# Startup order of the first macaron FFN: input and weight loads, high/low splits, and the PE transposes of the input row blocks

A Trainium2 kernel in raw Bass, reviewed for correctness before it was run.

## The reference

~~~python
import math
import jax, jax.numpy as jnp
from jax import lax
import numpy as np
D_MODEL = 1024
BATCH = 1
SEQ = 512
DEPTH = 1
MEM_LEN = 256
ATT_W = D_MODEL // 2
ATT_HD = 64
ATT_HEADS = ATT_W // ATT_HD
DILATED = ((128, 1), (512, 4), (2048, 16))
BLK = 128
ML_W = D_MODEL // 2
ML_HEADS = 4
ML_HD = ML_W // ML_HEADS
CHUNK = 128
CONV_K = 4
MIX_W = ATT_W + ML_W
SPLITS = [ATT_W, 2 * ATT_W, 3 * ATT_W, 3 * ATT_W + 2 * ML_W, 3 * ATT_W + 3 * ML_W, 3 * ATT_W + 4 * ML_W]
W_IN = 3 * ATT_W + 4 * ML_W + 2 * ML_HEADS
XA_HEADS = 4
XA_HD = D_MODEL // XA_HEADS
D_FF = ((8 * D_MODEL // 3 + 255) // 256) * 256
REL_BUCKETS = 32
REL_MAX_DIST = 2048
ALPHA = (2 * DEPTH) ** 0.25
BETA = (8 * DEPTH) ** -0.25
LN_EPS = 1e-5
NEG = -1e30
kernel_name = 'hymba_dilated_mlstm_macaron_deepnorm'
def layer_norm(x, g, b):
    xf = x.astype(jnp.float32)
    mu = jnp.mean(xf, -1, keepdims=True)
    var = jnp.mean(jnp.square(xf - mu), -1, keepdims=True)
    y = (xf - mu) * lax.rsqrt(var + LN_EPS)
    return (y * g.astype(jnp.float32) + b.astype(jnp.float32)).astype(x.dtype)
def swiglu(x, w_gate, w_up, w_down):
    return (jax.nn.silu(x @ w_gate) * (x @ w_up)) @ w_down
def t5_bucket(dist):
    exact = REL_BUCKETS // 2
    df = jnp.maximum(dist, 1).astype(jnp.float32)
    large = exact + (jnp.log(df / exact) / math.log(REL_MAX_DIST / exact) * (REL_BUCKETS - exact)).astype(jnp.int32)
    large = jnp.minimum(large, REL_BUCKETS - 1)
    return jnp.where(dist < exact, dist, large)
def band_offsets():
    qi = jnp.arange(BLK)[:, None]
    ki = jnp.arange(2 * BLK)[None, :]
    return qi + BLK - ki, ki
def branch_bias(rel_table, dilation, n_keys):
    off, _ = band_offsets()
    bucket = t5_bucket(dilation * jnp.clip(off, 0, n_keys))
    return jnp.transpose(rel_table.astype(jnp.float32)[bucket], (2, 0, 1))
def banded_attention(q, k, v, bias, n_keys):
    B, H, R, M, E = q.shape
    nb = M // BLK
    blocks = lambda t: t.reshape(B, H, R, nb, BLK, E)
    shift = lambda t: jnp.concatenate([jnp.zeros_like(t[:, :, :, :1]), t[:, :, :, :-1]], axis=3)
    qb, kb, vb = blocks(q), blocks(k), blocks(v)
    kk = jnp.concatenate([shift(kb), kb], axis=4)
    vv = jnp.concatenate([shift(vb), vb], axis=4)
    logits = jnp.einsum('bhrnqe,bhrnke->bhrnqk', qb, kk).astype(jnp.float32) * (ATT_HD ** -0.5)
    logits = logits + bias[:, None, None]
    off, ki = band_offsets()
    band = (off >= 0) & (off <= n_keys)
    valid = band[None] & ((jnp.arange(nb)[:, None, None] > 0) | (ki[None] >= BLK))
    logits = jnp.where(valid, logits, NEG)
    mx = jnp.max(logits, -1, keepdims=True)
    p = jnp.exp(logits - mx)
    s = jnp.sum(p, -1)
    o = jnp.einsum('bhrnqk,bhrnke->bhrnqe', p, vv) / s[..., None]
    lse = mx[..., 0] + jnp.log(s)
    return o.reshape(B, H, R, M, E), lse.reshape(B, H, R, M)
def dilated_branch(q, k, v, rel_table, window, dilation):
    B, H, S, E = q.shape
    span = dilation * BLK
    s_pad = -(-S // span) * span
    m_len = s_pad // dilation
    n_keys = window // dilation
    def fold(t):
        t = jnp.pad(t, ((0, 0), (0, 0), (0, s_pad - S), (0, 0)))
        return t.reshape(B, H, m_len, dilation, E).transpose(0, 1, 3, 2, 4)
    o, lse = banded_attention(fold(q), fold(k), fold(v), branch_bias(rel_table, dilation, n_keys), n_keys)
    o = o.transpose(0, 1, 3, 2, 4).reshape(B, H, s_pad, E)[:, :, :S]
    lse = lse.transpose(0, 1, 3, 2).reshape(B, H, s_pad)[:, :, :S]
    return o, lse
def dilated_attention(q, k, v, rel_table):
    outs, lses = [], []
    for window, dilation in DILATED:
        o, l = dilated_branch(q, k, v, rel_table, window, dilation)
        outs.append(o)
        lses.append(l)
    wts = jax.nn.softmax(jnp.stack(lses, 0), axis=0)
    return jnp.sum(wts[..., None] * jnp.stack(outs, 0), 0)
def causal_conv(x, w, b):
    S = x.shape[1]
    xp = jnp.pad(x, ((0, 0), (CONV_K - 1, 0), (0, 0)))
    y = b
    for j in range(CONV_K):
        y = y + xp[:, j:j + S] * w[j]
    return y
def mlstm(q, k, v, ig, fg):
    B, H, S, E = q.shape
    nc = S // CHUNK
    ch = lambda t: t.reshape(B, H, nc, CHUNK, E)
    q, k, v = ch(q), ch(k) * (E ** -0.5), ch(v)
    ig = ig.astype(jnp.float32).reshape(B, H, nc, CHUNK)
    logf = jax.nn.log_sigmoid(fg.astype(jnp.float32)).reshape(B, H, nc, CHUNK)
    b = jnp.cumsum(logf, -1)
    g = b[..., -1]
    a = g[..., None] - b + ig
    m_loc = jnp.max(a, -1)
    wa = jnp.exp(a - m_loc[..., None])
    c_loc = jnp.einsum('bhcl,bhcld,bhcle->bhcde', wa, v, k)
    n_loc = jnp.einsum('bhcl,bhcle->bhce', wa, k)
    def step(carry, inp):
        c, n, m = carry
        g_c, cl, nl, ml = inp
        m_new = jnp.maximum(g_c + m, ml)
        sp = jnp.exp(g_c + m - m_new)
        sl = jnp.exp(ml - m_new)
        c_new = sp[..., None, None] * c + sl[..., None, None] * cl
        n_new = sp[..., None] * n + sl[..., None] * nl
        return (c_new, n_new, m_new), (c, n, m)
    init = (jnp.zeros((B, H, E, E), jnp.float32), jnp.zeros((B, H, E), jnp.float32), jnp.zeros((B, H), jnp.float32))
    mv = lambda t: jnp.moveaxis(t, 2, 0)
    _, (c_prev, n_prev, m_prev) = lax.scan(step, init, (mv(g), mv(c_loc), mv(n_loc), mv(m_loc)))
    c_prev = jnp.moveaxis(c_prev, 0, 2)
    n_prev = jnp.moveaxis(n_prev, 0, 2)
    m_prev = jnp.moveaxis(m_prev, 0, 2)
    causal = jnp.tril(jnp.ones((CHUNK, CHUNK), bool))
    d_log = jnp.where(causal, b[..., :, None] - b[..., None, :] + ig[..., None, :], -jnp.inf)
    e_log = b + m_prev[..., None]
    m_t = jnp.maximum(e_log, jnp.max(d_log, -1))
    d_w = jnp.exp(d_log - m_t[..., None])
    e_w = jnp.exp(e_log - m_t)
    s_qk = jnp.einsum('bhcte,bhcse->bhcts', q, k) * d_w
    num = e_w[..., None] * jnp.einsum('bhcde,bhcte->bhctd', c_prev, q) + jnp.einsum('bhcts,bhcsd->bhctd', s_qk, v)
    den = e_w * jnp.einsum('bhce,bhcte->bhct', n_prev, q) + jnp.sum(s_qk, -1)
    h = num / jnp.maximum(jnp.abs(den), jnp.exp(-m_t))[..., None]
    return h.reshape(B, H, S, E)
def head_norm(h, g, n_heads):
    B, S, W = h.shape
    hf = h.astype(jnp.float32).reshape(B, S, n_heads, W // n_heads)
    mu = jnp.mean(hf, -1, keepdims=True)
    var = jnp.mean(jnp.square(hf - mu), -1, keepdims=True)
    y = ((hf - mu) * lax.rsqrt(var + LN_EPS)).reshape(B, S, W)
    return y * g.astype(jnp.float32)
def hybrid_mixer(x, w_in, conv_w, conv_b, ig_b, fg_b, ml_g, w_out, rel_table):
    B, S, _ = x.shape
    proj = x @ w_in
    qa, ka, va, qk_m, vm, om, gates = jnp.split(proj, SPLITS, axis=-1)
    heads = lambda t, h: t.reshape(B, S, h, -1).transpose(0, 2, 1, 3)
    att = dilated_attention(heads(qa, ATT_HEADS), heads(ka, ATT_HEADS), heads(va, ATT_HEADS), rel_table)
    att = att.transpose(0, 2, 1, 3).reshape(B, S, ATT_W).astype(x.dtype)
    qk_m = jax.nn.silu(causal_conv(qk_m, conv_w, conv_b))
    qm, km = jnp.split(qk_m, 2, axis=-1)
    ig = (gates[..., :ML_HEADS] + ig_b).transpose(0, 2, 1)
    fg = (gates[..., ML_HEADS:] + fg_b).transpose(0, 2, 1)
    h = mlstm(heads(qm, ML_HEADS), heads(km, ML_HEADS), heads(vm, ML_HEADS), ig, fg)
    h = h.transpose(0, 2, 1, 3).reshape(B, S, ML_W)
    h = jax.nn.sigmoid(om.astype(jnp.float32)) * h
    h = head_norm(h, ml_g, ML_HEADS).astype(x.dtype)
    return jnp.concatenate([att, h], axis=-1) @ w_out
def memory_attention(x, mem, wq, wkv, wo):
    B, S, _ = x.shape
    L = mem.shape[1]
    q = (x @ wq).reshape(B, S, XA_HEADS, XA_HD)
    kv = (mem @ wkv).reshape(B, L, 2, XA_HEADS, XA_HD)
    k, v = kv[:, :, 0], kv[:, :, 1]
    logits = jnp.einsum('bshe,bmhe->bhsm', q, k).astype(jnp.float32) * (XA_HD ** -0.5)
    p = jax.nn.softmax(logits, axis=-1)
    o = jnp.einsum('bhsm,bmhe->bshe', p, v).reshape(B, S, D_MODEL).astype(x.dtype)
    return o @ wo
def setup_inputs(seed: int = 0) -> dict:
    key = jax.random.key(seed)
    ks = jax.random.split(key, 20)
    f32 = jnp.float32
    nrm = lambda k, shape, scale: jax.random.normal(k, shape, f32) * scale
    return {
        'x': nrm(ks[0], (BATCH, SEQ, D_MODEL), 1.0),
        'mem': nrm(ks[1], (BATCH, MEM_LEN, D_MODEL), 1.0),
        'rel_bias': nrm(ks[2], (REL_BUCKETS, ATT_HEADS), 0.1),
        'ln_g': 1.0 + nrm(ks[3], (DEPTH, 4, D_MODEL), 0.02),
        'ln_b': nrm(ks[4], (DEPTH, 4, D_MODEL), 0.02),
        'ffn_w_gate': nrm(ks[5], (DEPTH, 2, D_MODEL, D_FF), D_MODEL ** -0.5),
        'ffn_w_up': nrm(ks[6], (DEPTH, 2, D_MODEL, D_FF), D_MODEL ** -0.5),
        'ffn_w_down': nrm(ks[7], (DEPTH, 2, D_FF, D_MODEL), BETA * D_FF ** -0.5),
        'w_in': nrm(ks[8], (DEPTH, D_MODEL, W_IN), D_MODEL ** -0.5),
        'conv_w': nrm(ks[9], (DEPTH, CONV_K, 2 * ML_W), CONV_K ** -0.5),
        'conv_b': nrm(ks[10], (DEPTH, 2 * ML_W), 0.02),
        'ig_bias': nrm(ks[11], (DEPTH, ML_HEADS), 0.1),
        'fg_bias': jnp.linspace(3.0, 6.0, ML_HEADS, dtype=f32)[None] + nrm(ks[12], (DEPTH, ML_HEADS), 0.1),
        'ml_norm_g': 1.0 + nrm(ks[13], (DEPTH, ML_W), 0.02),
        'w_out': nrm(ks[14], (DEPTH, MIX_W, D_MODEL), BETA * MIX_W ** -0.5),
        'xq_w': nrm(ks[15], (DEPTH, D_MODEL, D_MODEL), D_MODEL ** -0.5),
        'xkv_w': nrm(ks[16], (DEPTH, D_MODEL, 2 * D_MODEL), D_MODEL ** -0.5),
        'xo_w': nrm(ks[17], (DEPTH, D_MODEL, D_MODEL), BETA * D_MODEL ** -0.5),
    }
def reference(x, mem, rel_bias, ln_g, ln_b, ffn_w_gate, ffn_w_up, ffn_w_down, w_in, conv_w, conv_b,
              ig_bias, fg_bias, ml_norm_g, w_out, xq_w, xkv_w, xo_w):
    for l in range(DEPTH):
        x = layer_norm(ALPHA * x + 0.5 * swiglu(x, ffn_w_gate[l, 0], ffn_w_up[l, 0], ffn_w_down[l, 0]), ln_g[l, 0], ln_b[l, 0])
        x = layer_norm(ALPHA * x + hybrid_mixer(x, w_in[l], conv_w[l], conv_b[l], ig_bias[l], fg_bias[l],
                                                ml_norm_g[l], w_out[l], rel_bias), ln_g[l, 1], ln_b[l, 1])
        x = layer_norm(ALPHA * x + memory_attention(x, mem, xq_w[l], xkv_w[l], xo_w[l]), ln_g[l, 2], ln_b[l, 2])
        x = layer_norm(ALPHA * x + 0.5 * swiglu(x, ffn_w_gate[l, 1], ffn_w_up[l, 1], ffn_w_down[l, 1]), ln_g[l, 3], ln_b[l, 3])
    return x
_drawn_inputs = setup_inputs
def setup_inputs(seed=0):
    import zlib
    import numpy as np
    out = dict(_drawn_inputs(seed))
    spreads = {}
    factors = {'rel_bias': 8.0, 'conv_b': 8.0, 'ig_bias': 8.0, 'ml_norm_g': 8.0}
    for name, (base, spread) in spreads.items():
        noise = np.random.default_rng([zlib.crc32(name.encode()), seed]).standard_normal(out[name].shape)
        drawn = base * np.exp(spread * noise) if base else spread * noise
        out[name] = __import__('jax').numpy.asarray(drawn.astype(out[name].dtype))
    for name, factor in factors.items():
        out[name] = (out[name] * factor).astype(out[name].dtype)
    return out
~~~

## The kernel before

This version passed the check below.

Parts that the change does not touch are left out, as marked.

~~~python
import math
from contextlib import ExitStack
import concourse.bass as bass
from concourse import mybir
F32 = mybir.dt.float32
F32R = mybir.dt.float32r
ALU = mybir.AluOpType
ACT = mybir.ActivationFunctionType
AXX = mybir.AxisListType.X
P = 128
LN_EPS = 1e-5
ALPHA = 2 ** 0.25
RAW = 3
SPL = 6
AHEAD = 4
TAIL = 4
PTS = 5
def lin(const, per, i):
    return const if i is None else const + i * per
class Steps:
    def __init__(self, eng, sem):
        self.eng, self.sem, self.base, self.k = eng, sem, 0, 0
# ... lines 23 to 34 left out
def macaron_layer(nc, x, mem, rel_bias, ln_g, ln_b, w_gate, w_up, w_down, w_in, conv_w, conv_b,
                  ig_bias, fg_bias, ml_g, w_out, xq_w, xkv_w, xo_w, onehot, lnm, bias_rows, out):
    S, D = x.shape[1], x.shape[2]
    FF = w_gate.shape[3]
    KT = D // P
    NB = S // P
    MB = mem.shape[1] // P
    FT = FF // P
    AH = rel_bias.shape[1]
    AW = D // 2
    HD = AW // AH
    PAIRS = AH // 2
    MH = ig_bias.shape[1]
    MW = D // 2
    XH = 4
    XSCALE = (D // XH) ** -0.5
    CK = conv_w.shape[1]
    DIST = onehot.shape[1]
    NA = AH * NB
    NX = XH * NB
    assert (S, D, MB, MW // MH, KT, HD, CK) == (512, 1024, 2, P, 8, 64, 4)
    assert FT % 3 == 1 and (FT - TAIL) % SPL == 0 and SPL == 2 * RAW
    U_VA = 3 * FT
    U_QK = U_VA + 4
    U_C0 = U_QK + 2 * PAIRS
    U_VM = U_C0 + 2
    U_C1 = U_VM + 4
    U_OM = U_C1 + 2
    U_C2 = U_OM + 4
    U_XK = U_C2 + 4
    U_WO = U_XK + KT
    U_XV = U_WO + KT
    U_XQ = U_XV + KT
    U_XO = U_XQ + KT
    U_F2 = U_XO + KT
    U_END = U_F2 + 3 * FT
    U_FFN = [0, U_F2]
    SPLIT_STEPS = [9, 10, 12, 13]
    DOWN = [(2 * FT, FT, 0), (U_WO, KT, FT), (U_XO, KT, FT + KT), (U_F2 + 2 * FT, FT, FT + 2 * KT)]
    U_CONV = [U_C0, U_C0 + 1, U_C1, U_C1 + 1, U_C2, U_C2 + 1, U_C2 + 2, U_C2 + 3]
    G_QK = NB
    G_C0 = G_QK + 2 * PAIRS
    G_VM = G_C0 + 2
    G_C1 = G_VM + NB
    G_OM = G_C1 + 2
    G_C2 = G_OM + NB
    G_CONV = [G_C0, G_C0 + 1, G_C1, G_C1 + 1, G_C2, G_C2 + 1, G_C2 + 2, G_C2 + 3]
    ctx = ExitStack()
    with ctx:
        KB = 1024
        start = -(-nc.sbuf_base // 64) * 64
        size = (nc.sbuf_usable_end - start) // 64 * 64 - 64
        ctx.enter_context(nc.sbuf_tensor("slab", [P, (size + start - nc.sbuf_base) // 4], F32))
# ... lines 88 to 143 left out
        XTF = [0, ar + 121 * KB // 2]
# ... lines 145 to 155 left out
        pt = [at(f"pt{s}", [P, S], ar + (64 + 2 * s) * KB) for s in range(PTS)]
        ob = [at(f"ob{s}", [P, NB, P], ar + (74 + 2 * s if s < 2 else 52 + 2 * s) * KB) for s in range(MH)]
        ew = [at(f"ew{s}", [P, S], ar + (78 + 2 * s) * KB) for s in range(2)]
        vx = at("vx", [P, NB, MH, P + 1], ar + 82 * KB)
# ... lines 160 to 169 left out
        ps = [ctx.enter_context(nc.psum_tensor(f"ps{b}", [P, 512], F32)) for b in range(8)]
        def sem(name):
            return ctx.enter_context(nc.semaphore(name))
# ... lines 173 to 228 left out
        em_done = sem("em_done")
        kq_done = sem("kq_done")
        st_done = sem("st_done")
        mpv_done = sem("mpv_done")
        fin1_done = sem("fin1_done")
        hvar_done = sem("hvar_done")
        hr_done = sem("hr_done")
        hn_done = sem("hn_done")
        mtr_done = sem("mtr_done")
        mhi_done = sem("mhi_done")
        mlo_done = sem("mlo_done")
        xv_ev = sem("xv_ev")
        xk_ev = sem("xk_ev")
        xq_ev = sem("xq_ev")
        xl_ready = sem("xl_ready")
        xm_done = sem("xm_done")
        xe_done = sem("xe_done")
        xp_done = sem("xp_done")
        xt_done = sem("xt_done")
        xt_ev = sem("xt_ev")
        xo_ready = sem("xo_ready")
        a_step = sem("a_step")
        v_step = sem("v_step")
        block = ctx.enter_context(nc.Block())
        @block.sync
        def _(sp):
            def cols(w, c0, i=None, per=0):
                v = w.rearrange("(k p) c -> p k c", p=P)
                return v[:, :, c0:c0 + P] if i is None else v[:, :, bass.ds(c0 + i * per, P)]
            def load(c, src, i=None, rearr=True):
                if i is not None or c >= RAW:
                    sp.wait_ge(lo_done, lin(c - RAW + 1, SPL, i))
                dst = raw[c % RAW][:, :]
                if len(src.shape) == 3:
                    dst = dst.rearrange("p (k c) -> p k c", k=src.shape[1])
                sp.dma_start(dst, src).then_inc(raw_in[c % RAW], 16)
            def ffn(n):
                u0 = U_FFN[n]
                def up_tile(j, i=None):
                    load(u0 + 2 * j, cols(w_gate[0, n], j * P, i, 3 * P), i)
                    load(u0 + 2 * j + 1, cols(w_up[0, n], j * P, i, 3 * P), i)
                for j in range(3):
                    if u0 or j:
                        up_tile(j)
                with sp.Fori(1, FT // 3) as i:
                    for j in range(3):
                        up_tile(j, i)
                up_tile(FT - 1)
                d0 = u0 + 2 * FT
                with sp.Fori(0, (FT - TAIL) // SPL) as i:
                    for j in range(SPL):
                        load(d0 + j, w_down[0, n, bass.ds(j * P + i * (SPL * P), P), :], i)
                for k in range(FT - TAIL, FT):
                    load(d0 + k, w_down[0, n, k * P:(k + 1) * P, :])
            def load_x(b):
                sp.dma_start(xn[:, b, :], x[0, b * P:(b + 1) * P, :]).then_inc(x_in[b], 16)
            load_x(0)
            load_x(1)
            load(0, cols(w_gate[0, 0], 0))
            load(1, cols(w_up[0, 0], 0))
            load_x(2)
            load_x(3)
            ffn(0)
            def rows4(u, c0):
                v = w_in[0, :, c0:c0 + 512].rearrange("(k p) c -> p k c", p=P)
                for t in range(4):
                    load(u + t, v[:, 2 * t:2 * t + 2, :])
            def conv_pair(h):
                load(U_CONV[2 * h], cols(w_in[0], 3 * AW + h * P))
                load(U_CONV[2 * h + 1], cols(w_in[0], 3 * AW + MW + h * P))
            rows4(U_VA, 2 * AW)
            for p in range(PAIRS):
                load(U_QK + 2 * p, cols(w_in[0], p * P))
                load(U_QK + 2 * p + 1, cols(w_in[0], AW + p * P))
            conv_pair(0)
            rows4(U_VM, 3 * AW + 2 * MW)
            conv_pair(1)
            rows4(U_OM, 3 * AW + 3 * MW)
            conv_pair(2)
            conv_pair(3)
            for t in range(KT):
                load(U_XK + t, cols(xkv_w[0], t * P))
            for k in range(KT):
                load(U_WO + k, w_out[0, k * P:(k + 1) * P, :])
            for k in range(KT):
                load(U_XV + k, xkv_w[0, k * P:(k + 1) * P, D:2 * D])
            for t in range(KT):
                load(U_XQ + t, cols(xq_w[0], t * P))
            for k in range(KT):
                load(U_XO + k, xo_w[0, k * P:(k + 1) * P, :])
            ffn(1)
            for b in range(NB):
                for h in range(2):
                    c = slice(h * 512, h * 512 + 512)
                    sp.wait_ge(out_ready, 2 * b + h + 1)
                    sp.dma_start(out[0, b * P:(b + 1) * P, c], xn[:, b, c]).then_inc(row_out, 16)
            sp.wait_ge(row_out, 16 * 2 * NB)
        @block.gpsimd
        def _(pool):
            nc.gpsimd.memset(ident[:, :], 0.0).then_inc(pool_step, 1)
            nc.gpsimd.memset(sel[:, :, :], 0.0).then_inc(pool_step, 1)
            pool.wait_ge(pool_step, 2)
            nc.gpsimd.affine_select(out=ident[:, :], in_=ident[:, :], compare_op=ALU.not_equal, fill=1.0,
                                    base=0, pattern=[[-1, P]], channel_multiplier=1).then_inc(pool_ok, 1)
# ... lines 333 to 372 left out
        def _(pe):
            mm = nc.tensor.matmul
            def need(u, i=None):
                pe.wait_ge(lo_done, lin(u + 1, SPL, i))
            def three(dst, lh, ll, rh, rl, start, stop):
                mm(dst, lh, rh, start=start, stop=False)
                mm(dst, lh, rl, start=False, stop=False)
                return mm(dst, ll, rh, start=False, stop=stop)
            def cols_part(u, dst, xh, xl, k0, k1, rows=slice(None), used=True):
                s = u % SPL
                for k in range(k0, k1):
                    last = three(dst, whi[s][:, k * P:(k + 1) * P], wlo[s][:, k * P:(k + 1) * P],
                                 xh[:, k, rows], xl[:, k, rows], k == 0, k == KT - 1)
                if k1 == KT and used:
                    last.then_inc(unit_used, 1)
            def transpose_rows(n, b):
                if n == 0:
                    pe.wait_ge(x_in[b], 16)
                else:
                    pe.wait_ge(ln_done, NB * (n - 1) + b + 1)
                for k in range(KT):
                    last = nc.tensor.transpose(ps[2 * b + k // 4][:, (k % 4) * P:(k % 4 + 1) * P],
                                               xn[:, b, k * P:(k + 1) * P], ident[:, :])
                last.then_inc(xtr_done, 1)
            def ffn_up(n):
                u0, xh, xl = U_FFN[n], xth[3 * n], xtl[3 * n]
                def tile(f, i=None):
                    bank = 2 * (f % 3)
                    if i is not None or n or f >= 3:
                        pe.wait_ge(h_done, lin(FT * n + f - 2, 3, i))
                    need(u0 + 2 * f, i)
                    cols_part(u0 + 2 * f, ps[bank][:, :], xh, xl, 0, KT)
                    need(u0 + 2 * f + 1, i)
                    cols_part(u0 + 2 * f + 1, ps[bank + 1][:, :], xh, xl, 0, KT)
                for half in range(2):
                    pe.wait_ge(xlo_done, NB * 3 * n + 2 * half + 2)
                    rows = slice(half * 256, half * 256 + 256)
                    for u in range(4):
                        if half == 0:
                            need(u0 + u)
                        cols_part(u0 + u, ps[u][:, rows], xh, xl, 0, KT, rows, half == 1)
                        if half == 0 and (u == 2 or n == 0 and u == 1):
                            transpose_rows(3 * n, 3 if u == 2 else 2)
                tile(2)
                if n == 0:
                    bias_rows_and_conv_columns()
                with pe.Fori(1, FT // 3) as i:
                    for f in range(3):
                        tile(f, i)
                tile(FT - 1)
            def product(n, k, b, start, stop, halves=(0, 1)):
                u0, nk, h0 = DOWN[n]
                u, s = u0 + k, (h0 + k) % SPL
                for half in halves:
                    c = slice(half * 512, half * 512 + 512)
                    last = three(ps[2 * b + half][:, :], hhi[s][:, b * P:(b + 1) * P],
                                 hlo[s][:, b * P:(b + 1) * P], whi[u % SPL][:, c], wlo[u % SPL][:, c],
                                 start, stop)
                return last
            def need_both(n, k, i=None):
                need(DOWN[n][0] + k, i)
                pe.wait_ge(hlo_done, lin(DOWN[n][2] + k + 1, SPL, i))
            def open_block(n, b, k0=0, k1=TAIL, used=False):
                for k in range(k0, k1):
                    if b == 3:
                        need_both(n, k)
                    last = product(n, k, b, k == 0, False)
                    if used:
                        last.then_inc(unit_used, 1)
            def down(n, order, first):
                nk = DOWN[n][1]
                def k_tile(k, i=None):
                    need_both(n, k, i)
                    opening = k == 0 and i is None
                    for b in order:
                        if opening:
                            first(b)
                        last = product(n, k, b, opening, False)
                    last.then_inc(unit_used, 1)
                if nk > KT:
                    for k in range(SPL):
                        k_tile(k)
                    with pe.Fori(1, (nk - TAIL) // SPL) as i:
                        for k in range(SPL):
                            k_tile(k, i)
                else:
                    for b in order:
                        first(b)
                        open_block(n, b, used=b == order[-1])
                for b in range(NB):
                    for half in range(2):
                        end = b == NB - 1 and half == 1
                        for k in range(nk - TAIL, nk):
                            if b == 0 and half == 0:
                                need_both(n, k)
                            last = product(n, k, b, False, k == nk - 1, (half,))
                            if end:
                                last.then_inc(unit_used, 1)
                        if not end:
                            last.then_inc(acc_done, 1)
                    if n < 3 and b >= 1:
                        transpose_rows(n + 1, b - 1)
            def rows_block(u0, b, dst, xh, xl):
# ... lines 476 to 512 left out
            def project(u, g, k0=0, k1=KT):
                if k0 == 0:
                    need(u)
                    pe.wait_ge(pj_ev, g if g == G_QK else g - 1)
                cols_part(u, ps[6 + g % 2][:, :], xh, xl, k0, k1)
            project(U_QK, G_QK)
# ... lines 519 to 541 left out
            def transpose_p(n):
                pe.wait_ge(p_done, n + 1)
                if n >= 2:
                    pe.wait_ge(pt_done, n - 1)
                if n >= 11 and n % 8 == 3:
                    pe.wait_ge(mt_ev, (n - 11) // 8 + 1)
                for j in range(n % NB + 1):
# ... lines 549 to 563 left out
            def transpose_o(t):
                if t < PAIRS:
                    pe.wait_ge(o_done, 2 * NB * (t + 1))
                    pe.wait_ge(pt_done, min(8 * t + 10, NA))
                else:
                    pe.wait_ge(hn_done, t - PAIRS + 1)
                if t:
                    pe.wait_ge(mt_ev, t)
                o = ob[t % 2 if t < PAIRS else t - PAIRS]
                for i in range(NB):
                    last = nc.tensor.transpose(ps[3][:, i * P:(i + 1) * P], o[:, i, :], ident[:, :])
# ... lines 575 to 582 left out
            for n in range(NA):
# ... lines 584 to 587 left out
                attention(n)
                if n % 8 == 4 and n >= 12:
                    transpose_o((n - 12) // 8)
                if n == 2:
# ... lines 592 to 602 left out
            def kq(h, j):
# ... lines 604 to 606 left out
                if s < 2:
                    pe.wait_ge(lg_done, NA)
                else:
                    pe.wait_ge(st_done, s - 1)
                mm(ps[j % 2][:, 0:S - j * P], qk[(2 * h + 1) % 4][:, j * P:(j + 1) * P],
                   qk[(2 * h) % 4][:, j * P:S], start=True, stop=True).then_inc(kq_done, 1)
            def numerators(h):
                pe.wait_ge(st_done, NB * (h + 1))
                if h == 0:
                    pe.wait_ge(pj_ev, G_VM + NB)
                    pe.wait_ge(pool_ok, 3)
                    pe.wait_ge(o_done, NA)
                else:
                    pe.wait_ge(fin1_done, h)
                for i in range(NB):
# ... lines 622 to 627 left out
            def spread_g(h):
                if h == 0:
                    pe.wait_ge(pt_done, NA)
                else:
                    pe.wait_ge(e_done, NB * h)
                mm(ps[2][:, :], sel[:, h, :], grow[:, :], start=True, stop=True).then_inc(gb_ready, 1)
            def transpose_mem(b):
                if b == 0:
                    pe.wait_ge(mem_in, 16)
                    pe.wait_ge(pj_ev, G_C2 + 4)
                else:
                    pe.wait_ge(mlo_done, b)
                for k in range(KT):
# ... lines 641 to 643 left out
            def mem_key(t):
                if t == 0:
                    pe.wait_ge(mlo_done, MB)
                elif t >= 2:
                    pe.wait_ge(xk_ev, t - 1)
                need(U_XK + t)
                cols_part(U_XK + t, ps[6 + t % 2][:, 0:MB * P], mth, mtl, 0, KT)
            for h in range(MH):
# ... lines 652 to 654 left out
                if h == 0:
                    project(U_C1, G_C1)
                elif h == 1:
                    project(U_C2, G_C2)
                elif h == 2:
                    project(U_C2 + 3, G_C2 + 3)
                else:
                    for t in range(3):
                        mem_key(t)
                kq(h, 2)
                kq(h, 3)
                if h == 0:
                    project(U_C1 + 1, G_C1 + 1)
                    rows_group(U_OM, G_OM, 0)
                elif h == 1:
                    project(U_C2 + 1, G_C2 + 1)
                elif h == 2:
                    transpose_mem(0)
                else:
                    mem_key(3)
                numerators(h)
                if h == 0:
                    for b in range(1, NB):
                        rows_group(U_OM, G_OM, b)
                elif h == 1:
                    project(U_C2 + 2, G_C2 + 2)
                elif h == 2:
                    transpose_mem(1)
            mem_key(4)
# ... lines 684 to 686 left out
            def first(b):
                if b == 3:
                    pe.wait_ge(xk_ev, KT)
                elif b == 0:
                    pe.wait_ge(st_done, NB * MH)
                elif b == 2:
                    transpose_o(KT - 1)
                    pe.wait_ge(fin1_done, MH)
                else:
                    pe.wait_ge(mt_ev, KT)
            down(1, (3, 0, 2, 1), first)
            pe.wait_ge(xlo_done, NB * 2 + 2)
            for k in range(KT):
# ... lines 700 to 703 left out
                for b in range(MB):
                    for half in range(2):
                        c = slice(half * 512, half * 512 + 512)
                        last = three(ps[2 * b + half][:, :], mth[:, k, b * P:(b + 1) * P],
                                     mtl[:, k, b * P:(b + 1) * P], whi[u % SPL][:, c], wlo[u % SPL][:, c],
                                     k == 0, k == KT - 1)
# ... lines 710 to 719 left out
            for n in range(NX + 4):
                if 2 <= n < NX + 2:
# ... lines 722 to 728 left out
                    last.then_inc(xt_done, 1)
                if n < NX - NB and n % NB == 0:
                    query(2 + n // 2, 0, 4)
                elif n == NX - NB:
                    pe.wait_ge(xq_ev, KT)
                    open_block(2, 3, 0, 1)
                if n < NX:
# ... lines 736 to 745 left out
                    last.then_inc(xl_ready, 1)
                if n >= 6 and (n - 6) % NB < 2:
                    h, c = divmod(n - 6, NB)
                    if c == 0:
# ... lines 750 to 756 left out
                if n < NX - NB:
                    if n % NB:
                        query(2 + n // 2, 4 * (n % 2), 4 * (n % 2) + 4)
                elif n > NX - NB and n < NX:
                    open_block(2, 3, n - NX + NB, n - NX + NB + 1)
                elif n == NX:
                    pe.wait_ge(xe_done, NX)
                    open_block(2, 0, 0, 2)
                elif n == NX + 1:
                    open_block(2, 0, 2, 4)
            down(2, (1, 2), lambda b: pe.wait_ge(*{1: (xt_ev, NX), 2: (mt_ev, 2 * KT)}[b]))
# ... lines 768 to 770 left out
        def _(act):
# ... lines 772 to 774 left out
            def split(c, i=None):
                if c >= U_END:
                    return
                act.wait_ge(raw_in[c % RAW], lin(16 * (c // RAW + 1), 16 * SPL // RAW, i))
                if i is not None or c >= SPL:
                    act.wait_ge(unit_used, lin(c - SPL + 1, SPL, i))
                fn(whi[c % SPL][:, :], raw[c % RAW][:, :], ACT.Copy).then_inc(hi_done, 1)
            def split_act(n, k, src, i=None):
                u0, nk, h0 = DOWN[n]
                if i is not None or k >= SPL:
                    act.wait_ge(unit_used, lin(u0 + k - SPL + 1, SPL, i))
                fn(hhi[(h0 + k) % SPL][:, :], src, ACT.Copy).then_inc(hhi_done, 1)
# ... lines 787 to 805 left out
            def ffn_up(n):
                u0 = U_FFN[n]
                act.preload_act_table_set("exp_and_others")
                def tile(f, i=None):
                    split(u0 + 2 * f + AHEAD, i)
                    act.wait_ge(unit_used, lin(u0 + 2 * f + 1, SPL, i))
                    if i is not None or n or f >= 3:
                        act.wait_ge(h_done, lin(FT * n + f - 2, 3, i))
                    fn(eg[n][f % 3][:, :], ps[2 * (f % 3)][:, :], ACT.Tanh, scale=0.5).then_inc(eg_ready, 1)
# ... lines 815 to 821 left out
                    for f in range(3):
                        tile(f, i)
                if n == 0:
                    act.wait_ge(scr_out, 16)
                for k in range(3):
                    split_h(n, k)
                tile(FT - 1)
            def ffn_down(n):
                u0 = DOWN[3 * n][0]
                act.preload_act_table_set("natural_log_exp_and_others")
                with act.Fori(0, (FT - TAIL) // SPL) as i:
                    for k in range(SPL):
                        split(u0 + k + AHEAD, i)
                        split_h(n, k + 3, i)
                split_h(n, FT - 1)
                tail(3 * n)
            def mt_down(n):
                split(DOWN[n][0] + AHEAD)
                split(DOWN[n][0] + 1 + AHEAD)
                for k in range(4, KT):
                    split_mt(n, k)
                    if k < 6:
                        split(DOWN[n][0] + k - 2 + AHEAD)
                tail(n)
            def tail(n):
                ut = DOWN[n][0] + DOWN[n][1] - TAIL
                split(ut + AHEAD)
                inv_std(n, 0)
                split(ut + AHEAD + 1)
                inv_std(n, 1)
                if n < 3:
                    x_hi(n + 1, 0)
                inv_std(n, 2)
                if n < 3:
                    x_hi(n + 1, 1)
                split(ut + AHEAD + 2)
                split(ut + AHEAD + 3)
                inv_std(n, 3)
                if n < 3:
                    x_hi(n + 1, 2)
            x_hi(0, 0)
            x_hi(0, 1)
            split(0)
            split(1)
            x_hi(0, 2)
            split(2)
            x_hi(0, 3)
            split(3)
            ffn_up(0)
            ffn_down(0)
            def evacuate(g, dst, ready, value, func=ACT.Copy, scale=1.0, bank=None):
                act.wait_ge(ready, value)
                src = ps[6 + g % 2 if bank is None else bank][:, :]
                if len(dst.shape) == 3:
                    src = src.rearrange("p (h c) -> p h c", h=dst.shape[1])
                fn(dst, src, func, scale=scale).then_inc(pj_ev, 1)
            def va_block(b):
                ready = (grp_done, b + 1) if b < 3 else (unit_used, U_VA + 4)
                evacuate(b, va[:, b, :], *ready, bank=2 * b)
            split(U_VA + 4)
            va_block(0)
            split(U_VA + 5)
            va_block(1)
            x_hi(1, 3)
            va_block(2)
            split(U_VA + 6)
            split(U_VA + 7)
            va_block(3)
            act.wait_ge(gate_mm, 1)
            fn(gates[:, :, :], ps[1][:, 0:NB * 2 * MH].rearrange("p (b c) -> p b c", b=NB), ACT.Copy)\
                .then_inc(gate_ev, 1)
            def qk_tile(t):
                evacuate(G_QK + t, qk[t % 4][:, :], unit_used, U_QK + t + 1)
            def conv_tile(t):
                if t >= 2:
                    act.wait_ge(conv_out, t - 1)
                evacuate(G_CONV[t], craw[t % 2][:, CK - 1:], unit_used, U_CONV[t] + 1)
            def conv_tanh(t):
                act.wait_ge(conv_y, t + 1)
                fn(craw[t % 2][:, CK - 1:], cy[t % 2][:, :], ACT.Tanh, scale=0.5).then_inc(conv_tanh_done, 1)
            split(U_QK + 4)
            qk_tile(0)
            act.wait_ge(fabs_done, 1)
            step.link(fn(r_e[:, :], r_e[:, :], ACT.Exp, scale=-1.0))
            fn(r_e[:, :], r_e[:, :], ACT.Ln, bias=1.0).then_inc(flog_done, 1)
            split(U_QK + 5)
            qk_tile(1)
            act.preload_act_table_set("exp_and_others")
            def exp_min():
# ... lines 911 to 928 left out
            for n in range(NA):
                if n % 4 == 0:
                    t = 1 + n // 4
                    if 2 <= t < 2 * PAIRS:
                        qk_tile(t)
                    elif t >= 2:
                        conv_tile(t - 2 * PAIRS)
                if n >= 2:
                    p_copy(n - 2)
                if n % 8 == 4 and n >= 12:
                    mt_copy((n - 12) // 8)
                probs(n)
# ... lines 941 to 948 left out
            def vm_block(b):
                ready = (grp_done, 3 + b + 1) if b < 3 else (unit_used, U_VM + 4)
                evacuate(G_VM + b, vx[:, b, :, 0:P], *ready)
            def om_block(b):
                ready = (grp_done, 6 + b + 1) if b < 3 else (unit_used, U_OM + 4)
                evacuate(G_OM + b, om[:, b, :], *ready, func=ACT.Tanh, scale=0.5)
            act.wait_ge(pool_ok, 3)
# ... lines 956 to 1065 left out
            for n in range(NX + 5):
                if n % 2 == 0 and 2 <= n <= 12:
                    query(1 + n // 2)
                if 2 <= n < NX + 2:
# ... lines 1070 to 1075 left out
                if n < NX:
# ... lines 1077 to 1079 left out
                    fn(xp[n % 3][:, :], ps[n % 2][:, 0:MB * P], ACT.Exp, bias=nmax[:, n:n + 1],
                       accum_out=rsum[:, n:n + 1]).then_inc(xe_done, 1)
                if n % 2 == 1 and n < 12:
                    split(U_XQ + 2 + n // 2 + AHEAD)
                if n >= 7 and (n - 7) % NB < 2:
                    h, c = divmod(n - 7, NB)
                    t = 2 * h + c
# ... lines 1087 to 1095 left out
        def _(dve):
# ... lines 1097 to 1116 left out
            def norm(n, b):
                for h in range(2):
                    if b < NB - 1 or h == 0:
                        dve.wait_ge(acc_done, (2 * NB - 1) * n + 2 * b + h + 1)
                    else:
                        dve.wait_ge(unit_used, DOWN[n][0] + DOWN[n][1])
                    half = xn[:, b, h * 512:(h + 1) * 512]
                    step.link(v.scalar_tensor_tensor(out=half, in0=half, scalar=ALPHA, in1=ps[2 * b + h][:, :],
                                                     op0=ALU.mult, op1=ALU.add))
                    step.inc(v.bn_stats(stats[:, h, :], half))
                dve.wait_ge(v_step, step.base + step.k)
                v.bn_aggr(mv[:, b, :], stats[:, :, :]).then_inc(var_done, 1)
# ... lines 1129 to 1133 left out
                if n < 3:
                    v.scalar_tensor_tensor(out=xn[:, b, :], in0=xn[:, b, :], scalar=rstd[:, b:b + 1],
                                           in1=gb[:, 1, :], op0=ALU.mult, op1=ALU.add).then_inc(ln_done, 1)
                else:
                    for h in range(2):
                        c = slice(h * 512, h * 512 + 512)
                        v.scalar_tensor_tensor(out=xn[:, b, c], in0=xn[:, b, c], scalar=rstd[:, b:b + 1],
                                               in1=gb[:, 1, c], op0=ALU.mult, op1=ALU.add).then_inc(out_ready, 1)
            def split_h(n, k, i=None):
                src = hb[n][:, k * S:(k + 1) * S] if i is None else hb[n][:, bass.ds(k * S + i * (SPL * S), S)]
                split_act(3 * n, k, src, i)
            def split_mt(n, k):
                split_act(n, k, mt[n][:, k * S:(k + 1) * S])
            def ffn_up(n):
                u0 = U_FFN[n]
                def tile(f, i=None):
# ... lines 1150 to 1155 left out
                    dve.wait_ge(unit_used, lin(u0 + 2 * f + 2, SPL, i))
                    dst = hb[n][:, f * S:(f + 1) * S] if i is None else hb[n][:, bass.ds(f * S + i * (3 * S), S)]
                    v.scalar_tensor_tensor(out=dst, in0=e[:, :], scalar=0.25, in1=ps[bank + 1][:, :],
                                           op0=ALU.mult, op1=ALU.mult).then_inc(h_done, 1)
# ... lines 1160 to 1171 left out
                    step.enter(i - 1, 3)
                    for f in range(3):
                        tile(f, i)
                step.leave(FT // 3 - 1, 3)
                for k in range(3):
                    split_h(n, k)
                tile(FT - 1)
            def ffn_down(n):
                u0 = DOWN[3 * n][0]
                with dve.Fori(0, (FT - TAIL) // SPL) as i:
                    for k in range(SPL):
                        split(u0 + k + AHEAD, i)
                        split_h(n, k + 3, i)
                split_h(n, FT - 1)
                tail(3 * n)
            def mt_down(n):
                split(DOWN[n][0] + AHEAD)
                split(DOWN[n][0] + 1 + AHEAD)
                for k in range(4, KT):
                    split_mt(n, k)
                    if k < 6:
                        split(DOWN[n][0] + k - 2 + AHEAD)
                tail(n)
            def tail(n):
                ut = DOWN[n][0] + DOWN[n][1] - TAIL
                split(ut + AHEAD)
                norm(n, 0)
                split(ut + AHEAD + 1)
                norm(n, 1)
                if n < 3:
                    x_lo(n + 1, 0)
                norm(n, 2)
                if n < 3:
                    x_lo(n + 1, 1)
                split(ut + AHEAD + 2)
                split(ut + AHEAD + 3)
                norm(n, 3)
                if n < 3:
                    x_lo(n + 1, 2)
            step.link(v.memset(eps_col[:, :], LN_EPS))
            x_lo(0, 0)
            x_lo(0, 1)
            split(0)
            split(1)
            x_lo(0, 2)
            split(2)
            x_lo(0, 3)
            split(3)
            ffn_up(0)
            ffn_down(0)
            split(U_VA + 4)
            split(U_VA + 5)
            x_lo(1, 3)
            split(U_VA + 6)
            split(U_VA + 7)
            for s in range(2):
                step.link(v.memset(craw[s][:, 0:CK - 1], 0.0))
            step.link(v.memset(r_one[:, :], 1.0))
            split(U_QK + 4)
            dve.wait_ge(grow_ready, 1)
            step.link(v.tensor_scalar(r_ig[:, :], ps[3][0:MH, :], gbias[:, 0:1], None, ALU.add))
            step.link(v.tensor_scalar(r_f[:, :], ps[5][0:MH, :], gbias[:, 1:2], None, ALU.add))
            v.scalar_tensor_tensor(out=r_e[:, :], in0=r_f[:, :], scalar=-1.0, in1=r_f[:, :],
                                   op0=ALU.mult, op1=ALU.max).then_inc(fabs_done, 1)
            dve.wait_ge(flog_done, 1)
            step.link(v.scalar_tensor_tensor(out=r_f[:, :], in0=r_f[:, :], scalar=0.0, in1=r_e[:, :],
                                             op0=ALU.min, op1=ALU.subtract))
            step.link(v.tensor_tensor_scan(r_sum[:, :], r_one[:, :], r_f[:, :], 0.0, ALU.mult, ALU.add))
            step.link(v.tensor_tensor(r_a[:, :], r_ig[:, :], r_sum[:, :], ALU.subtract))
            step.link(v.tensor_tensor_scan(grow[:, :], r_a[:, :], r_a[:, :], 0.0, ALU.max, ALU.max))
            v.scalar_tensor_tensor(out=r_f[:, :], in0=r_sum[:, :], scalar=-1.0, in1=grow[:, :],
                                   op0=ALU.mult, op1=ALU.subtract).then_inc(rows_done, 1)
            split(U_QK + 5)
            def logits(n):
                h, i = divmod(n, NB)
                w = (i + 1) * P
                dve.wait_ge(lg_ready, n + 1)
                if i == 0:
                    dve.wait_ge(wb_in[h % 2], 16 * (h // 2 + 1))
                if n >= 3:
                    dve.wait_ge(tr_done, n - 2)
                v.scalar_tensor_tensor(out=lg[n % 3][:, 0:w], in0=ps[n % 2][:, 0:w], scalar=HD ** -0.5,
                                       in1=wb[h % 2][:, S - w:S], op0=ALU.mult, op1=ALU.add).then_inc(lg_done, 1)
                dve.wait_ge(lg_done, n + 1)
                v.tensor_reduce(nmax[:, n:n + 1], lg[n % 3][:, 0:w], AXX, ALU.max, negate=True).then_inc(nmax_done, 1)
            def divide(n):
                h, i = divmod(n, NB)
                p = h // 2
                dve.wait_ge(pv_done, n + 1)
                if n % 8 == 0 and p >= 2:
                    dve.wait_ge(ot_done, p - 1)
                step.link(v.reciprocal(rinv[:, n:n + 1], rsum[:, n:n + 1]))
# ... lines 1264 to 1309 left out
            def weigh(h, j):
# ... lines 1311 to 1314 left out
                if s < PTS:
                    dve.wait_ge(pv_done, NA + s - PTS + 1)
                else:
                    dve.wait_ge(mpv_done, (s - PTS) // NB + 1)
                v.scalar_tensor_tensor(out=pt[(NA + s) % PTS][:, 0:w], in0=ps[j % 2][:, 0:w], scalar=float(P) ** -0.5 / 4,
# ... lines 1320 to 1356 left out
            def head_norm(h):
                o = ob[h]
                dve.wait_ge(v_step, step.k + step.base)
                dve.wait_ge(hr_done, 1 if h < MH - 1 else 2)
                for i in range(NB):
                    step.inc(v.tensor_scalar(o[:, i, :], o[:, i, :], hmv[:, h, i, 0:1], hrs[:, h, i:i + 1],
# ... lines 1363 to 1441 left out
            for n in range(NX + 1):
# ... lines 1443 to 1446 left out
                if n >= 1:
# ... lines 1448 to 1450 left out
                    v.tensor_scalar(xp[m % 3][:, :], xp[m % 3][:, :], rinv[:, m:m + 1], None, ALU.mult)\
                        .then_inc(xp_done, 1)
                if n % 2 == 1 and n < 12:
                    split(U_XQ + 2 + n // 2 + AHEAD)
                if n in SPLIT_STEPS:
# ... lines 1456 to 1474 left out
_INS = ['x', 'mem', 'rel_bias', 'ln_g', 'ln_b', 'ffn_w_gate', 'ffn_w_up', 'ffn_w_down', 'w_in', 'conv_w', 'conv_b',
        'ig_bias', 'fg_bias', 'ml_norm_g', 'w_out', 'xq_w', 'xkv_w', 'xo_w']
def kernel(**inputs):
# ... lines 1478 to 1485 left out
    for name, a in named:
        arrays[f"in_{name}"] = a
        args.append(nc.dram_tensor(f"in_{name}", a.shape, mybir.dt.from_np(a.dtype), kind="ExternalInput").ap())
    args.append(nc.dram_tensor("bias_rows", (lnm.shape[0], P, lnm.shape[1]), F32).ap())
    args.append(nc.dram_tensor("out", inputs['x'].shape, F32, kind="ExternalOutput").ap())
# ... lines 1491 to 1494 left out
~~~

## The change

The change shortens the start of the kernel by getting the first weight tiles on chip earlier. The SP queue interleaves the first four gate and up tiles with the four row blocks of `x`. The scalar and vector engines split each weight tile as soon as it can arrive instead of waiting behind the next `x` block. On the tensor engine the transposes of row blocks 2 and 3 move one weight unit later, so that the first matmuls are not held up by the later `x` loads. The second FFN is meant to keep its existing order.

~~~diff
--- before.py
+++ after.py
@@ -266,11 +266,10 @@
                 u0 = U_FFN[n]
                 def up_tile(j, i=None):
                     load(u0 + 2 * j, cols(w_gate[0, n], j * P, i, 3 * P), i)
                     load(u0 + 2 * j + 1, cols(w_up[0, n], j * P, i, 3 * P), i)
-                for j in range(3):
-                    if u0 or j:
-                        up_tile(j)
+                for j in range(0 if u0 else 2, 3):
+                    up_tile(j)
                 with sp.Fori(1, FT // 3) as i:
                     for j in range(3):
                         up_tile(j, i)
                 up_tile(FT - 1)
@@ -282,13 +281,15 @@
                     load(d0 + k, w_down[0, n, k * P:(k + 1) * P, :])
             def load_x(b):
                 sp.dma_start(xn[:, b, :], x[0, b * P:(b + 1) * P, :]).then_inc(x_in[b], 16)
             load_x(0)
+            load(0, cols(w_gate[0, 0], 0))
             load_x(1)
-            load(0, cols(w_gate[0, 0], 0))
             load(1, cols(w_up[0, 0], 0))
+            load(2, cols(w_gate[0, 0], P))
             load_x(2)
             load_x(3)
+            load(3, cols(w_up[0, 0], P))
             ffn(0)
             def rows4(u, c0):
                 v = w_in[0, :, c0:c0 + 512].rearrange("(k p) c -> p k c", p=P)
                 for t in range(4):
@@ -410,10 +411,12 @@
                     for u in range(4):
                         if half == 0:
                             need(u0 + u)
                         cols_part(u0 + u, ps[u][:, rows], xh, xl, 0, KT, rows, half == 1)
-                        if half == 0 and (u == 2 or n == 0 and u == 1):
-                            transpose_rows(3 * n, 3 if u == 2 else 2)
+                        if half == 0 and u == 2 and n:
+                            transpose_rows(3 * n, 3)
+                        elif half == 0 and u >= 2:
+                            transpose_rows(3 * n, u)
                 tile(2)
                 if n == 0:
                     bias_rows_and_conv_columns()
                 with pe.Fori(1, FT // 3) as i:
@@ -859,15 +862,15 @@
                 inv_std(n, 3)
                 if n < 3:
                     x_hi(n + 1, 2)
             x_hi(0, 0)
+            split(0)
             x_hi(0, 1)
-            split(0)
             split(1)
+            split(2)
             x_hi(0, 2)
-            split(2)
+            split(3)
             x_hi(0, 3)
-            split(3)
             ffn_up(0)
             ffn_down(0)
             def evacuate(g, dst, ready, value, func=ACT.Copy, scale=1.0, bank=None):
                 act.wait_ge(ready, value)
@@ -1209,15 +1212,15 @@
                 if n < 3:
                     x_lo(n + 1, 2)
             step.link(v.memset(eps_col[:, :], LN_EPS))
             x_lo(0, 0)
+            split(0)
             x_lo(0, 1)
-            split(0)
             split(1)
+            split(2)
             x_lo(0, 2)
-            split(2)
+            split(3)
             x_lo(0, 3)
-            split(3)
             ffn_up(0)
             ffn_down(0)
             split(U_VA + 4)
             split(U_VA + 5)
~~~

## The check

The check is the build for the chip, then a run in the instruction-level simulator with its race detector on. The run must end, and the outputs must be finite and agree with the reference within bounds. The ways it can end:

A. it passes
B. a data race: two accesses to the same memory (SBUF, PSUM or DRAM) that nothing orders, a PSUM bank conflict among them
C. a semaphore race: a wait that different increments can meet, or an increment or clear that is not ordered with a wait and can change what the wait sees
D. deadlock or hang: instructions wait on each other for ever, whether the build finds the cycle, the simulator stops, or the run times out
E. NaN or inf turns up in an output or on the way
F. wrong values: finite, but they differ from the reference by more than the check allows
G. a read of memory that was never written or still holds another tile's data, or an access out of bounds
H. the build refuses the kernel: no space, an operand or instruction that the hardware rules do not allow, or a check of the builder such as low-precision accumulation
I. the chip stops the program with an error

## The review, before the run

**Loads.** `load(0)` to `load(2)` use `raw[0..2]` with no wait, since c < RAW. `load(3)` reuses `raw[0]` and waits `lo_done >= 1`. It is queued after all four `load_x` calls, so that wait cannot hold back the `x` data. `range(0 if u0 else 2, 3)` leaves units 4 and 5 for `ffn(0)`, which wait `lo_done` 2 and 3. For `u0 = U_F2` it still loads j = 0, 1, 2. Units 2 and 3 take gate and up columns from `P`, as `up_tile(1)` did. No unit is lost or loaded twice, and the per-slot `raw_in` order is unchanged.

**Splits, first FFN.** ACT and DVE both run x0, s0, x1, s1, s2, x2, s3, x3. Units below SPL need no `unit_used` wait. `hi_done` and `lo_done` still rise in unit order.

**PE, n = 0.** `xlo_done >= 2` releases banks 0–3 before units 0–3 write them.
- Unit 2 needs `lo_done >= 3`, and split(2) precedes x2 on both engines.
- After unit 2, block 2 is transposed into banks 4 and 5. That releases x2 and then split(3).
- Unit 3 needs `lo_done >= 4`, which is now reachable. Block 3 then goes into banks 6 and 7.
- Half 1 waits `xlo_done >= 4`, and `tile(2)` writes banks 4 and 5 only after that.

There is no cycle here and no bank is reused early.

**PE, n = 1.** This is the place that deserves the least trust. The old test was `half == 0 and (u == 2 or n == 0 and u == 1)`, so the second FFN transposed block 3 exactly once, at u = 2. The new code is:

`if half == 0 and u == 2 and n:` → `transpose_rows(3 * n, 3)`
`elif half == 0 and u >= 2:` → `transpose_rows(3 * n, u)`

The `elif` does not exclude n = 1.
- n = 1, u = 2 takes the first branch: `transpose_rows(3, 3)`.
- n = 1, u = 3 fails `u == 2`, falls to the `elif`, and calls `transpose_rows(3, 3)` again.

`down(2)` has already issued blocks 0–2, so `xtr_done` reaches 16 at the first call and 17 at the second. The body of `x_hi` is elided. By the pattern of the counts, block 3 of n = 3 is released at 16, so ACT starts reading `ps[6]` and `ps[7]` after the first call. DVE `x_lo(3, 3)` follows with its own read of those banks.

The second call rewrites both banks. Its waits are `ln_done >= 12`, already met by the first call, and before it `need(u0 + 3)`. Unit `u0 + 3` is `ut + AHEAD + 3` in `tail(2)`, which is split before `norm(2, 3)` and before either engine handles block 3. The wait that covers those readers, `xlo_done >= 16`, stands at the start of half 1, after the rewrite.

Only `need(u0 + 3)` and unit 3's 24 matmuls lie between the two transposes, and the matmuls carry no further semaphore from ACT or DVE. The PE write to banks 6 and 7 is therefore unordered with the ACT and DVE reads of the same bytes. The PSUM page of the Trainium skill says a TensorE write and another engine's access to one bank and quadrant at once is a collision.

**Other effects of the duplicate.** The rewritten data is identical, because `xn[:, 3, :]` does not change until `norm(3, 3)`. Finite wrong values are therefore unlikely to be the first symptom. No later block waits on `xtr_done`, so the extra increment hangs nothing and shifts no later wait. The FFN tiles use banks 0–5. `down(3)` reuses banks 6 and 7 on PE after half 1's wait.

**Shapes, dtypes, numerics.** These are unchanged, and no new memory is read.

Chances: A 5%, B 89%, C 2%, D 1%, E 0.5%, F 1%, G 0.5%, H 0.5%, I 0.5%.

Forecast: B

## The result

The version failed with a data race.

~~~text
PsumBankConflict: PSUM bank conflict (core 0): PE WRITE(ps6) and the earlier Activation READ(ps6) both use PSUM bank 6, partitions 0-31, and nothing orders them: the earlier instruction is Activation instruction #450 and engine PE is only synchronized with Activation instructions through #447. Two engines may not access one 2048-byte PSUM bank within the same 32-partition quadrant at the same time, reads included and whether or not their bytes overlap (here partitions 0-127 on Activation and 0-127 on PE): the bank is one single-ported RAM per partition and the hardware does not arbitrate. On trn2 the NEFF runs to completion and NRT reports TRAINIUM_NC_ERROR_TYPE_PSUM_COLLISION (NRT_EXEC_COMPLETED_WITH_ERR, code 1004), a colliding read can return corrupted data and a colliding Activation or DVE write is mostly dropped; measured for every pairing of a PE write, an Activation read or write and a DVE read or write in one block, clean across quadrants and across banks. Order the two with a semaphore wait, or put them on different banks. (neuron-cc's scheduler fences such pairs, in a pass concourse does not run; Tile serializes the accesses to each PSUM bank.)
Prior Instruction I-6197 : ACT Activation wait:S[xtr_done]>=16 out=[dt.float32r@xth3_119_set+384:[[4096, 128], [512, 4], [1, 128]]] in=[dt.float32@ps6_set:[[512, 128], [1, 512]], 0, 1, 0] func=ActivationFunctionType.Copy  update:S[xhi_done]++1
Current Instruction I-4329 :  PE Matmult wait:S[ln_done]>=12 out=[dt.float32@ps6_set:[[512, 128], [1, 128]]] in=[dt.float32@ident_65_set:[[128, 128], [1, 128]], dt.float32@xn_49_set+3072:[[4096, 128], [1, 128]]] start_tensor_calc=True stop_tensor_calc=True is_transpose=True tile_size=(128, 128) tile_position=(0, 0) 
~~~

## The repair

A later version passed the same check. Against the failing version:

~~~diff
--- before.py
+++ after.py
@@ -406,22 +406,22 @@
                     need(u0 + 2 * f + 1, i)
                     cols_part(u0 + 2 * f + 1, ps[bank + 1][:, :], xh, xl, 0, KT)
                 for half in range(2):
                     pe.wait_ge(xlo_done, NB * 3 * n + 2 * half + 2)
                     rows = slice(half * 256, half * 256 + 256)
                     for u in range(4):
                         if half == 0:
                             need(u0 + u)
                         cols_part(u0 + u, ps[u][:, rows], xh, xl, 0, KT, rows, half == 1)
-                        if half == 0 and u == 2 and n:
-                            transpose_rows(3 * n, 3)
-                        elif half == 0 and u >= 2:
-                            transpose_rows(3 * n, u)
+                        if n == 0 and half == 0 and u >= 2:
+                            transpose_rows(0, u)
+                        elif n and half == 0 and u == 2:
+                            transpose_rows(3, 3)
                 tile(2)
                 if n == 0:
                     bias_rows_and_conv_columns()
                 with pe.Fori(1, FT // 3) as i:
                     for f in range(3):
                         tile(f, i)
                 tile(FT - 1)
             def product(n, k, b, start, stop, halves=(0, 1)):
                 u0, nk, h0 = DOWN[n]
~~~

## Why

**The fault.** In `ffn_up` on the tensor engine the old test was `if half == 0 and (u == 2 or n == 0 and u == 1):`. For n = 1 it held once, at u = 2, and transposed block 3. The change replaced it with two branches:

- `if half == 0 and u == 2 and n:` calls `transpose_rows(3 * n, 3)`.
- `elif half == 0 and u >= 2:` calls `transpose_rows(3 * n, u)`.

The second branch was meant for n = 0 but does not test n. In the second FFN, u = 2 takes the first branch and calls `transpose_rows(3, 3)`. Then u = 3 fails `u == 2`, falls to the `elif`, and calls `transpose_rows(3, 3)` again.

**How the message comes about.** `transpose_rows` increments `xtr_done` once per block. Four blocks for each of four layer inputs make 16, and the first `transpose_rows(3, 3)` brings the count to 16. The prior instruction in the message waits `S[xtr_done]>=16`, reads `ps6` and writes `xth3` at offset 384, which is row block 3 of the second FFN's input. So the read is released by the first call.

The current instruction is a transpose of `xn` at offset 3072 (3 × 1024, block 3) into `ps6`, waiting `S[ln_done]>=12`. That is NB · (n − 1) + b + 1 = 4 · 2 + 3 + 1, the wait at the head of `transpose_rows(3, 3)`. Both calls produce this instruction. The first call cannot be the one reported, because the activation read waits for that call to complete. It is therefore the second.

Nothing between the two calls waits for the block 3 reads:

- `need(u0 + 3)` waits for a weight split that both engines issue in `tail(2)` before they handle block 3.
- `ln_done >= 12` was already met by the first call.
- The wait that would cover the reads, `xlo_done` at 4 · 3 · 1 + 2 + 2 = 16, stands at the start of half 1, after the rewrite.

The tool says the same: PE is synchronized only through Activation #447, and the read is #450.

**The repair.** The new tests are `if n == 0 and half == 0 and u >= 2:` and `elif n and half == 0 and u == 2:`. For n = 1 only u = 2 passes, so the second transpose no longer exists. This is a cure: the surplus write is gone, where an added wait would have kept a useless rewrite.

For n = 0 the blocks are still transposed at u = 2 and u = 3, as in the failing version. Writing the calls as `transpose_rows(0, u)` and `transpose_rows(3, 3)` changes no value.

The reordered loads on SP and the reordered splits on the scalar and vector engines have nothing to do with the fault. The repair leaves them alone, and the version with them passes.

**Not settled.** The report names only the Activation read of `ps6`. The later transposes of the second call also rewrite `ps7`, and the vector engine's `x_lo` probably reads both banks, but neither pair is reported. Which Activation instruction #447 is does not follow from the printed code.

## On a chip

It could do harm: the PSUM page of the Trainium skill records that a TensorE write overlapping a ScalarE read in one bank and quadrant raises `PSUM_COLLISION` (status 1004) and mostly gives the reader wrong data, even though the rewritten values here are the same. Whether the two would overlap in time is not shown, since the matmuls of one weight unit lie between the two transposes and may give the read time to finish.

## The review in hindsight

The review was right in letter and cause. The deciding step was to evaluate the new branches for n = 1 as well as n = 0: "n = 1, u = 3 fails `u == 2`, falls to the `elif`, and calls `transpose_rows(3, 3)` again." It then counted `xtr_done` to 16 at the first call, which is the wait value in the tool's report. It also checked each PE wait between the two calls and showed that none covers the block 3 readers.

One small flaw: it stated "DVE `x_lo(3, 3)` follows with its own read of those banks" as fact, though the body of `x_lo` is left out and the run reports only the Activation read. The forecast did not depend on it.

## What to carry to other kernels

When a condition shared by several calls is split into `if` and `elif`, list which (n, u) pairs reach each branch before and after the change; check that a branch meant for one caller cannot be reached by another. A repeated PSUM write of identical data is still a conflict if readers released by the first write may be running. For each write to a bank, find the wait that covers that bank's last readers, and check that it stands before the write.
